# A change to a kernel

A Trainium2 kernel in Tile. Each change is traced through the code before it is run; then its result is given, and at the end why.

## The inputs

From the reference program:

~~~python
D_MODEL = 1024
BATCH = 1
SEQ = 256
DEPTH = 2
GRID_W = 64
CTX_LEN = 256
HEAD_DIM = 64
EPS = 1e-6
NEG = -1e30
N_MOD = 6
SCALE = HEAD_DIM ** -0.5
ROPE_HALF = HEAD_DIM // 2
ROPE_AXIS_FREQS = ROPE_HALF // 2
ROPE_THETA = 10000.0
SWA_Q_HEADS = 8
SWA_KV_HEADS = 2
SWA_GROUP = SWA_Q_HEADS // SWA_KV_HEADS
WINDOW = 128
BLOCK = 128
SWA_WIDTH = SWA_Q_HEADS * HEAD_DIM
SWA_KV_WIDTH = SWA_KV_HEADS * HEAD_DIM
DIFF_HEADS = 4
DIFF_V_DIM = 2 * HEAD_DIM
DIFF_QK_WIDTH = DIFF_HEADS * 2 * HEAD_DIM
DIFF_WIDTH = DIFF_HEADS * DIFF_V_DIM
ATTN_IN = SWA_WIDTH + 2 * SWA_KV_WIDTH + 2 * DIFF_QK_WIDTH + DIFF_WIDTH
POOL_WINDOWS = (2, 4, 8, 16)
POOL_GROUPS = 4
POOL_WIDTH = D_MODEL // 2
POOL_GDIM = POOL_WIDTH // POOL_GROUPS
LRU_WIDTH = D_MODEL // 2
LRU_BLOCKS = 8
LRU_BDIM = LRU_WIDTH // LRU_BLOCKS
CONV_W = 4
CONV_LEFT = CONV_W // 2
LRU_C = 8.0
REC_IN = POOL_WIDTH + 2 * LRU_WIDTH
MIX_WIDTH = SWA_WIDTH + DIFF_WIDTH
PEER_HEADS = 8
PEER_NKEYS = 128
PEER_QDIM = 256
~~~

The reference program's inputs, by name, type and shape:

~~~text
x: float32 [1, 256, 1024]
c: float32 [1, 1024]
ctx: float32 [1, 256, 1024]
c_ctx: float32 [1024]
w_mod: float32 [2, 1024, 6144]
b_mod: float32 [2, 6144]
norm_mix: float32 [2, 1024]
norm_ffn: float32 [2, 1024]
w_out: float32 [2, 1024, 1024]
attn_w_in: float32 [1, 1024, 2304]
swa_sink: float32 [1, 8]
diff_lambda: float32 [1, 4, 64]
diff_subln: float32 [1, 128]
rec_w_in: float32 [1, 1024, 1536]
pool_w: float32 [1, 4, 128, 128]
pool_scale: float32 [1, 512]
lru_conv_w: float32 [1, 4, 512]
lru_conv_b: float32 [1, 512]
lru_wa: float32 [1, 2, 8, 64, 64]
lru_ba: float32 [1, 2, 512]
lru_wx: float32 [1, 2, 8, 64, 64]
lru_bx: float32 [1, 2, 512]
lru_lambda: float32 [1, 2, 512]
peer_wq: float32 [2, 1024, 2048]
peer_subkeys: float32 [2, 8, 2, 128, 128]
peer_u: float32 [2, 16384, 1024]
peer_v: float32 [2, 16384, 1024]
final_norm: float32 [1024]
~~~

## The kernel

This version passes the check below. Parts that the changes do not touch are left out, as marked.

~~~python
import math
from contextlib import ExitStack
import concourse.bass as bass
import concourse.tile as tile
from concourse import mybir
F32 = mybir.dt.float32
F32R = mybir.dt.float32r
BF16 = mybir.dt.bfloat16
F16 = mybir.dt.float16
I32 = mybir.dt.int32
U32 = mybir.dt.uint32
AF = mybir.ActivationFunctionType
OP = mybir.AluOpType
AX = mybir.AxisListType
PSUM = bass.MemoryType.PSUM
DRAM = bass.MemoryType.DRAM
D = 1024
P = 128
C = D // P
LC = 256
LL = 256
T = LC + LL
EPS = 1e-6
HD = 64
SC = HD ** -0.5
LAM0 = 0.8 - 0.6 * math.exp(0.0)
NK = 128
# ... lines 28 to 35 left out
POOLW = (2, 4, 8, 16)
class Trunk:
    def __init__(self, tc, a):
        self.tc, self.nc, self.a = tc, tc.nc, a
        self.es = ExitStack()
    def pool(self, es, name, bufs=1, space=None):
        kw = {} if space is None else {"space": space}
        return es.enter_context(self.tc.tile_pool(name=name, bufs=bufs, **kw))
    def setup(self):
        nc, a = self.nc, self.a
        k = self.k = self.pool(self.es, "konst")
        self.w = self.pool(self.es, "weights")
        self.hp = self.pool(self.es, "acts")
        self.sm = self.pool(self.es, "small", 2)
        self.dram = self.pool(self.es, "scratch", 1, DRAM)
        self.ct = k.tile([P, C, 2], F32, name="ct")
# ... lines 52 to 58 stand in the diff
        nc.gpsimd.dma_start(self.nw, a["norms"])
        it = k.tile([P, P], F32, name="it")
        nc.gpsimd.iota(it, pattern=[[1, P]], base=0, channel_multiplier=-1,
                       allow_small_or_imprecise_dtypes=True)
        self.ident = k.tile([P, P], F32, name="ident")
        nc.vector.tensor_scalar(self.ident, it, 0.0, None, op0=OP.is_equal)
        self.iota = k.tile([P, P], F32, name="iota")
# ... lines 66 to 72 left out
    def mod_dots(self, l, n, ss=(0, 1)):
        nc = self.nc
        r = self.mp.tile([P, D], F32, tag="wm", name="wm", bufs=2)
        nc.sync.dma_start(r, self.a["wmodT"][l, n])
        for s in ss:
            j = self.mp.tile([P, D], F32, tag="modjunk", name="mj", bufs=1)
            nc.vector.scalar_tensor_tensor(j, r, 1.0, self.cb[:, s], op0=OP.mult, op1=OP.mult,
                                           accum_out=self.mv[l][:, n, s:s + 1])
    def mod_first(self, ps):
        nc = self.nc
        acc = [ps.tile([P, 2, T], F32, tag="S", name=f"macc{i}") for i in range(2)]
        for c in range(C):
            for x in range(2):
                r = self.w.tile([P, D], F32, tag="raw", name="wm0", bufs=4)
                nc.sync.dma_start(r, self.a["wmod0"][c, :, x * D:(x + 1) * D])
                for y in range(2):
                    nc.tensor.matmul(acc[x][:2, y], self.ct[:, c], r[:, y * 512:(y + 1) * 512],
# ... lines 90 to 98 stand in the diff
        for x in range(2):
            for y in range(2):
                if y:
                    nc.vector.tensor_copy(row[:, x * 2 + y], acc[x][:2, y])
                else:
                    nc.scalar.activation(row[:, x * 2 + y], acc[x][:2, y], AF.Copy)
        pt = ps.tile([P, 16, 2], F32, tag="sm", name="pmt")
        for n in range(16):
            nc.tensor.transpose(pt[:, n], row[:, n // 4, (n % 4) * P:(n % 4 + 1) * P], self.ident[:2, :2])
        nc.vector.tensor_copy(self.mv[0][:, :16], pt)
# ... lines 109 to 119 left out
    def mvec(self, l, m, c, s):
        return self.mv[l][:, m * 8 + c, s:s + 1]
    def rsqrt(self, y, x):
        V = self.nc.vector
        V.tensor_scalar(y.bitcast(I32), x.bitcast(I32), -0.5, 1597463007.0, op0=OP.mult, op1=OP.add)
        t = self.sm.tile(list(y.shape), F32, tag="rt", name="rt")
        for _ in range(3):
# ... lines 127 to 129 left out
    def norm_bcast(self, ps, np_, t0, t1):
# ... lines 131 to 137 left out
        nt = n // P
        pq = ps.tile([P, nt], F32, tag="sm", name="pq")
# ... lines 140 to 144 left out
        rs = self.sm.tile([P, nt], F32, tag="rs", name="rs")
        self.rsqrt(rs, ms)
        pb = ps.tile([P, n], F32, tag="mm", name="pb")
# ... lines 148 to 153 left out
    def h_tiles(self):
        return (self.hp.tile([P, C, T], F32R, tag="hh", name="hh"),
                self.hp.tile([P, C, T], F32R, tag="hl", name="hl"))
    def make_h(self, ps, l, half, t0, t1, out=None, o0=0, mid=None):
        nc, n = self.nc, t1 - t0
        with ExitStack() as es:
# ... lines 160 to 165 left out
            for c in range(C):
                y = np_.tile([P, n], F32, tag="hy", name="hy", bufs=3)
                nc.vector.tensor_tensor(y, self.XT[:, c, t0:t1], pb, op=OP.mult)
                for s in range(2):
                    u0, u1 = max(t0, s * LC), min(t1, (s + 1) * LC)
                    if u0 < u1:
                        nc.scalar.activation(y[:, u0 - t0:u1 - t0], y[:, u0 - t0:u1 - t0], AF.Identity,
                                             bias=self.mvec(l, half * 3, c, s),
                                             scale=self.mvec(l, half * 3 + 1, c, s))
# ... lines 175 to 178 left out
    def split(self, hi, lo, x):
        self.nc.scalar.activation(hi, x, AF.Copy)
        self.nc.vector.tensor_tensor(lo, x, hi.bitcast(F32), op=OP.subtract)
    def load_split(self, src, lo_engine=None, hi_dve=False):
        nc = self.nc
        r = self.w.tile([P, D], F32, tag="raw", name="wr", bufs=4)
        nc.sync.dma_start(r, src)
        hi = self.w.tile([P, D], F32R, tag="whi", name="whi", bufs=3)
        lo = self.w.tile([P, D], F32R, tag="wlo", name="wlo", bufs=3)
        if hi_dve:
            nc.vector.tensor_copy(hi, r)
        else:
            nc.scalar.activation(hi, r, AF.Copy)
        (lo_engine or nc.vector).tensor_tensor(lo, r, hi.bitcast(F32), op=OP.subtract)
        return hi, lo
    def mm3(self, out, w, h, t0, t1):
        nc = self.nc
        (whi, wlo), (hh, hl) = w, h
        for c in range(C):
            s = slice(c * P, (c + 1) * P)
            nc.tensor.matmul(out, whi[:, s], hh[:, c, t0:t1], start=c == 0, stop=False)
            nc.tensor.matmul(out, whi[:, s], hl[:, c, t0:t1], start=False, stop=False)
            nc.tensor.matmul(out, wlo[:, s], hh[:, c, t0:t1], start=False, stop=c == C - 1)
    def w_out(self, ps, l, mix, t0, t1):
        nc, n = self.nc, t1 - t0
        for d in range(C):
            w = self.load_split(self.a["w_out"][l, d])
            p = ps.tile([P, n], F32, tag="mm", name="po")
            self.mm3(p, w, mix, 0, n)
            for s in range(2):
                u0, u1 = max(t0, s * LC), min(t1, (s + 1) * LC)
                if u0 < u1:
                    x = self.XT[:, d, u0:u1]
                    nc.vector.scalar_tensor_tensor(x, p[:, u0 - t0:u1 - t0], self.mvec(l, 2, d, s), x,
                                                   op0=OP.mult, op1=OP.add)
    def attention(self):
        nc, a = self.nc, self.a
        with ExitStack() as es:
            ps = self.pool(es, "psA", 2, PSUM)
            self.mod_first(ps)
            h = self.make_h(ps, 0, 0, 0, T, mid=lambda: self.mod_first_fin(ps))
            ap = self.pool(es, "attn")
            cos = ap.tile([P, LL], F32, name="cos")
            sin = ap.tile([P, LL], F32, name="sin")
            msk = ap.tile([P, 2, P], BF16, name="msk")
            ib = ap.tile([P, P], BF16, name="ib")
            nc.vector.tensor_copy(ib, self.ident)
            nc.gpsimd.dma_start(cos, a["cos"])
            nc.gpsimd.dma_start(sin, a["sin"])
            nc.gpsimd.dma_start(msk, a["mask"])
            sink = ap.tile([P, 8], F32, name="sink")
            nc.gpsimd.dma_start(sink, bass.AP(tensor=a["sink"].tensor, offset=a["sink"].offset,
                                            ap=[[0, P], [1, 8]]))
# ... lines 232 to 244 stand in the diff
                    j = wk.tile([P, HD], F32, tag="lj", name="lj")
                    nc.vector.scalar_tensor_tensor(j, lv[:, 2 * i], 1.0, lv[:, 2 * i + 1], op0=OP.mult,
                                                           op1=OP.mult, accum_out=e2[:, i:i + 1])
                nc.scalar.activation(e2, e2, AF.Exp)
                nlam = ap.tile([P, 1], F32, name="nlam")
                nc.vector.tensor_tensor(nlam, e2[:, 1:2], e2[:, 0:1], op=OP.subtract)
                nc.vector.tensor_scalar(nlam, nlam, -LAM0, None, op0=OP.add)
# ... lines 252 to 271 stand in the diff
            self.make_h(ps, 0, 1, LC, T, self.hf, LC)
    def u_step(self, ps, l, j, h, t0, t1, raw=False):
        nc, n = self.nc, t1 - t0
        w = self.load_split(self.a["uT"][l, j], nc.gpsimd, raw)
        p = ps.tile([P, n], F32, tag="mm", name="pu")
        self.mm3(p, w, h, t0, t1)
        g = self.w.tile([P, T], F32, tag="gel", name="gel", bufs=3)[:, :n]
        nc.scalar.activation(g, p, AF.Copy if raw else AF.Gelu)
        nc.scalar.dma_start(self.Gd[l][j][:, t0:t1], g)
    def u_fill(self, ps, h):
        for j in range(XU):
            self.u_step(ps, 0, j, h, 0, LC, True)
            yield
# ... lines 285 to 406 stand in the diff
        sk = rp.tile([P, 16, NK], F32, name="skey")
        nc.sync.dma_start(sk, a["skeys"][l])
        st = [rp.tile([P, 16, NK], F32, name=f"st{i}") for i in range(nt)]
        for hp in range(16):
            w = self.load_split(a["wq"][l, hp])
            p = ps.tile([P, n], F32, tag="mm", name="pq")
            self.mm3(p, w, h, 0, n)
            qT = rp.tile([P, n], F32, tag="qT", name="qT", bufs=2)
            nc.scalar.activation(qT, p, AF.Copy)
            s = ps.tile([P, nt, NK], F32, tag="sm", name="pscore")
            for i in range(nt):
                nc.tensor.matmul(s[:, i], qT[:, i * P:(i + 1) * P], sk[:, hp], start=True, stop=True)
            for i in range(nt):
                if i % 2:
                    nc.scalar.activation(st[i][:, hp], s[:, i], AF.Copy)
# ... lines 422 to 426 left out
    def route_tile(self, l, ps, rp, s, it, Wd):
        nc = self.nc
        V = nc.vector
# ... lines 430 to 476 left out
        V.tensor_reduce(z, e, axis=AX.X, op=OP.add)
        V.reciprocal(z, z)
        V.tensor_tensor(e, e, z[:, :, None].to_broadcast([P, HEADS, TOPK]), op=OP.mult)
        V.tensor_scalar(e, e, WSC, None, op0=OP.mult)
        pt = ps.tile([P, 3, P], F32, tag="sm", name="ptr")
# ... lines 482 to 490 left out
        HB = 4
        lag = []
        def flush(x):
            stg, A, B, u0, t0 = x
            for q0 in range(u0, u0 + HB, 4):
                pw = ps.tile([P, 4, P], F32, tag="pw", name="pw")
# ... lines 497 to 503 left out
        for t0 in range(0, P, TG):
            stg = rp.tile([P, NK, TG], F32, tag="stg", name="stg", bufs=2)
            for u0 in range(t0, t0 + TG, HB):
                A = rp.tile([P, HB, P], F16, tag="A", name="A", bufs=4)
                B = rp.tile([P, 2, HB, P], F16, tag="B", name="B", bufs=4)
# ... lines 509 to 522 left out
    def peer(self, l, t0, extra=None):
# ... lines 524 to 527 left out
        with ExitStack() as es:
            ps = self.pool(es, f"psU{l}", 2, PSUM)
            h = self.make_h(ps, l, 1, t0, T) if l else self.hf
            rp = self.pool(es, f"route{l}")
            r = self.routing(l, ps, rp, None, h, n, Wd)
            next(r)
            es.enter_context(self.tc.manual_schedule(engines={mybir.EngineType.PE}))
# ... lines 535 to 537 left out
            for j in range(NK):
                self.u_step(ps, l, j, h, LC if l == 0 and j < XU else 0, n)
                pe += 0.5 if l == 0 and j < XU else 1.0
                while done * pet < total * pe * PACE:
                    c = next(r, None)
                    if c is None:
                        break
# ... lines 545 to 555 stand in the diff
                    wb = vp.tile([P, n // TG, JB, TG], F32, tag="wb", name="wb")
                    nc.sync.dma_start(wb, Wd[:, :, j:j + JB, :].rearrange("g i j t -> i g j t"))
                g = vp.tile([P, n], F32, tag="gr", name="gr", bufs=3)
                nc.sync.dma_start(g, Gd[j])
                if l == 0 and j < XU:
                    nc.scalar.activation(g[:, :LC], g[:, :LC], AF.Gelu)
                w = self.load_split(a["vT"][l, j])
                G = vp.tile([P, n], F32, tag="G", name="G")
                nc.vector.tensor_tensor(G.rearrange("p (g t) -> p g t", t=TG), wb[:, :, j % JB, :],
                                        g.rearrange("p (g t) -> p g t", t=TG), op=OP.mult)
                gh = vp.tile([P, n], F32R, tag="gh", name="gh")
                gl = vp.tile([P, n], F32R, tag="gl", name="gl")
                self.split(gh, gl, G)
                for d in range(C):
                    s = slice(d * P, (d + 1) * P)
# ... lines 571 to 578 left out
            for d in range(C):
                for s in range(2):
                    u0, u1 = max(t0, s * LC), min(T, (s + 1) * LC)
                    if u0 < u1:
                        x = self.XT[:, d, u0:u1]
                        nc.vector.scalar_tensor_tensor(x, y[d][:, u0 - t0:u1 - t0], self.mvec(l, 5, d, s), x,
                                                       op0=OP.mult, op1=OP.add)
    def mod_rest(self):
        for n in range(40, 48):
            self.mod_dots(0, n)
            yield
        self.mod_fin(0, 5)
        for n in range(48):
            self.mod_dots(1, n, (0, 1) if n < 16 else (1,))
# ... lines 593 to 723 stand in the diff
            ps = self.pool(es, "psF", 2, PSUM)
            fp = self.pool(es, "fin", 2)
            pb = self.norm_bcast(ps, fp, LC, T)
            for c in range(C):
                o = fp.tile([P, LL], F32, tag="fo", name="fo")
                nc.vector.scalar_tensor_tensor(o, pb, self.nw[:, 4, c:c + 1], self.XT[:, c, LC:],
                                               op0=OP.mult, op1=OP.mult)
                nc.sync.dma_start(self.a["out"][c * P:(c + 1) * P], o)
    def run(self):
        self.setup()
        self.Gd = [self.dram.tile([NK, P, T - l * LC], F32, name=f"Gd{l}") for l in range(2)]
# ... lines 735 to 740 stand in the diff
def _layout(i):
    import numpy as np
    f = {k: np.asarray(v) for k, v in i.items()}
    o = {}
    def blocks(w):
        k, n = w.shape[-2:]
        lead = w.shape[:-2]
        w = w.reshape(lead + (k // P, P, n // P, P))
        m = len(lead)
        return w.transpose(tuple(range(m)) + (m + 2, m + 1, m, m + 3)).reshape(lead + (n // P, P, k))
    def chunks(v):
        v = v.reshape(v.shape[:-1] + (v.shape[-1] // P, P))
        return np.moveaxis(v, -1, 0)
    seq = np.concatenate([f["ctx"][0], f["x"][0]], axis=0)
# ... lines 755 to 780 left out
    for gi, nm in enumerate(("lru_wa", "lru_wx")):
# ... lines 782 to 800 left out
    rc = [1.0 / (np.clip(t - x // 2 + x, 0, LL) - np.clip(t - x // 2, 0, LL)) for x in POOLW]
# ... lines 802 to 818 left out
~~~

## The check

Each version is built for the chip and then run in the instruction-level simulator with its race detector on. The run must end, and the outputs must be finite and agree with the reference within bounds. A version can fail by a data race, a semaphore race, a deadlock, NaN or inf, wrong values, a read of memory that it has not written, or a refusal by the build. The simulator fills memory that was never written with NaN and refuses most reads of bytes that still belong to an earlier tile. Tile gives a tile its slot at its first write; tiles of one tag take their slots in the order in which the code first writes them, while other ready work may be reordered; a deadlock over slots is found when the kernel is built.

## Change 1, to the kernel above

~~~diff
--- before.py
+++ after.py
@@ -52,7 +52,6 @@
         nc.sync.dma_start(self.ct, a["ccT"])
         self.XT = k.tile([P, C, T], F32, name="XT")
         nc.scalar.activation(self.ct, self.ct, AF.Silu)
-        self.cb = k.tile([P, 2, D], F32, name="cb")
         self.bm = k.tile([P, 2, 48], F32, name="bm")
         nc.gpsimd.dma_start(self.bm, a["bmod"])
         self.nw = k.tile([P, 5, C], F32, name="nw")
@@ -90,9 +89,14 @@
                                      start=c == 0, stop=c == C - 1)
             if c < 4:
                 nc.sync.dma_start(self.XT[:, c * 2:c * 2 + 2], self.a["xT"][:, c * 2:c * 2 + 2])
+        self.macc = acc
+    def mod_pool(self, es, l):
+        nc = self.nc
+        self.mp = self.pool(es, f"modp{l}")
+        self.cb = self.mp.tile([P, 2, D], F32, name="cb")
         nc.sync.dma_start(self.cb, bass.AP(tensor=self.a["cc"].tensor, offset=self.a["cc"].offset,
                                            ap=[[0, P], [1, 2 * D]]))
-        self.macc = acc
+        nc.scalar.activation(self.cb, self.cb, AF.Silu)
     def mod_first_fin(self, ps):
         nc, acc = self.nc, self.macc
         row = self.hp.tile([2, 4, T], F32, tag="hl", name="mrow")
@@ -232,13 +236,12 @@
             sub = ap.tile([P, P], F32, name="sub")
             nc.gpsimd.dma_start(sub, bass.AP(tensor=a["subln"].tensor, offset=a["subln"].offset,
                                            ap=[[0, P], [1, P]]))
-            lv = ap.tile([P, 4, HD], F32, name="lv")
-            nc.gpsimd.dma_start(lv, bass.AP(tensor=a["dlam"].tensor, offset=a["dlam"].offset,
-                                          ap=[[0, P], [1, 4 * HD]]))
             with ExitStack() as es2:
                 wk = self.pool(es2, "projw", 2)
-                self.mp = self.pool(es2, "modp0")
-                nc.scalar.activation(self.cb, self.cb, AF.Silu)
+                self.mod_pool(es2, 0)
+                lv = self.mp.tile([P, 4, HD], F32, name="lv")
+                nc.gpsimd.dma_start(lv, bass.AP(tensor=a["dlam"].tensor, offset=a["dlam"].offset,
+                                                ap=[[0, P], [1, 4 * HD]]))
                 self.project(ps, ap, wk, h, cos, sin)
                 e2 = ap.tile([P, 2], F32, name="e2")
                 for i in range(2):
@@ -252,20 +255,17 @@
                 nc.vector.tensor_scalar(sub, sub, 1.0 - LAM0, None, op0=OP.mult)
             for m in range(2, 5):
                 self.mod_fin(0, m)
-            mx = ap.tile([P, 2, C, LC], F32R, name="mix")
-            mix = (mx[:, 0], mx[:, 1])
+            self.hf = self.h_tiles()
+            mix = tuple(x[:, :, LC:] for x in self.hf)
             cst = (sink, msk, ib, sub, nlam)
             wk = self.pool(es, "attw", 2)
-            for tt in range(2):
-                for _ in self.att_tile(ps, wk, tt, mix, cst):
-                    pass
+            for _ in self.att_seg(ps, wk, 0, mix, cst):
+                pass
             self.w_out(ps, 0, mix, 0, LC)
-            self.hf = self.h_tiles()
             hc = self.make_h(ps, 0, 1, 0, LC, self.hf)
             f = self.u_fill(ps, hc)
-            for tt in range(2, 4):
-                for _ in self.att_tile(ps, wk, tt, mix, cst):
-                    next(f, None)
+            for _ in self.att_seg(ps, wk, 1, mix, cst):
+                next(f, None)
             self.w_out(ps, 0, mix, LC, T)
             for _ in f:
                 pass
@@ -285,122 +285,146 @@
     def project(self, ps, ap, wk, h, cos, sin):
         nc, a = self.nc, self.a
         qk = []
-        vt = ap.tile([P, 4, 5, P], F32, name="vt")
+        vt = ap.tile([P, 4, 4, P], F32, name="vt")
+        vh = ap.tile([P, 4, 4, HD], F32R, name="vh")
+        vl = ap.tile([P, 4, 4, HD], F32R, name="vl")
+        for x in (vh, vl):
+            nc.gpsimd.memset(x.bitcast(F32), 0.0)
         rest = [(0, n) for n in range(16, 40)]
         for nt in range(18):
             w = self.load_split(a["w_in"][nt], nc.gpsimd)
             p = ps.tile([P, T], F32, tag="mm", name="pp")
             self.mm3(p, w, h, 0, T)
             if nt < 13:
-                o = ap.tile([P, T], F32, name=f"qk{nt}")
-                qk.append(o)
-                nc.scalar.activation(o[:, :LC], p[:, :LC], AF.Copy)
+                hi = ap.tile([P, T], F32R, name=f"qh{nt}")
+                lo = ap.tile([P, T], F32R, name=f"ql{nt}")
+                qk.append((hi, lo))
+                self.split(hi[:, :LC], lo[:, :LC], p[:, :LC])
                 sw = wk.tile([P, LL], F32, tag="sw", name="sw")
                 for b in range(4):
                     nc.scalar.activation(sw[b * 32:(b + 1) * 32],
                                          p[(b ^ 1) * 32:(b ^ 1) * 32 + 32, LC:], AF.Copy)
                 nc.vector.tensor_tensor(sw, sw, sin, op=OP.mult)
-                nc.vector.tensor_tensor(o[:, LC:], p[:, LC:], cos, op=OP.mult)
-                nc.vector.tensor_tensor(o[:, LC:], o[:, LC:], sw, op=OP.add)
+                o = wk.tile([P, LL], F32, tag="ro", name="ro")
+                nc.vector.tensor_tensor(o, p[:, LC:], cos, op=OP.mult)
+                nc.vector.tensor_tensor(o, o, sw, op=OP.add)
+                nc.vector.tensor_copy(hi[:, LC:], o)
+                nc.gpsimd.tensor_tensor(lo[:, LC:], o, hi[:, LC:].bitcast(F32), op=OP.subtract)
             else:
                 o = wk.tile([P, T], F32, tag="vT", name="vT")
                 nc.scalar.activation(o, p, AF.Copy)
                 pt = ps.tile([P, 4, P], F32, tag="sm", name="ptv")
                 for b in range(4):
                     nc.tensor.transpose(pt[:, b], o[:, b * P:(b + 1) * P], self.ident)
-                nc.vector.tensor_copy(vt[:, :, nt - 13], pt)
+                if nt == 13:
+                    self.split(vh[:, :, 0::3], vl[:, :, 0::3], pt.rearrange("p b (i e) -> p b i e", i=2))
+                else:
+                    nc.vector.tensor_copy(vt[:, :, nt - 14], pt)
             for _ in range(2):
                 if rest:
                     self.mod_dots(*rest.pop(0))
-        self.vt, self.qk = vt, qk
-    def att_tile(self, ps, wk, tt, mix, cst):
+        self.vt, self.vs, self.qk = vt, (vh, vl), qk
+    def scores(self, ps, tt, pr, nk, cst):
+        nc, qk, swa = self.nc, self.qk, pr < 4
+        t = slice(tt * P, (tt + 1) * P)
+        (qh, ql), (kh, kl) = (qk[pr], qk[4]) if swa else (qk[pr + 1], qk[pr + 5])
+        mask = swa and tt >= 2
+        S = ps.tile([P, 2, T], F32, tag="S", name="S")[:, :, :nk]
+        for n, (x, y) in enumerate(((qh, kh), (qh, kl), (ql, kh))):
+            for i in range(2):
+                r = slice(i * HD, i * HD + HD)
+                nc.tensor.matmul(S[:, i], x[r, t], y[r, :nk], start=n == 0, stop=n == 2 and not mask)
+        if mask:
+            mb = 3 if tt == 2 else 2
+            for i in range(2):
+                nc.tensor.matmul(S[:, i, mb * P:(mb + 1) * P], cst[2], cst[1][:, tt - 2], start=False, stop=True)
+        return S
+    def softmax(self, wk, S, pr, nk, cst):
+        nc, swa = self.nc, pr < 4
+        mx = wk.tile([P, 2], F32, tag="mx", name="mx", bufs=4)
+        nc.vector.tensor_reduce(mx, S, axis=AX.X, op=OP.max)
+        if swa:
+            sk = cst[0][:, pr:pr + 5:4]
+            nc.vector.scalar_tensor_tensor(mx, mx, SC, sk, op0=OP.mult, op1=OP.max)
+            nc.vector.tensor_scalar(mx, mx, -1.0, None, op0=OP.mult)
+        else:
+            nc.vector.tensor_scalar(mx, mx, -SC, None, op0=OP.mult)
+        E = wk.tile([P, 2, T], F32, tag="E", name="E")[:, :, :nk]
+        sume = wk.tile([P, 2], F32, tag="sume", name="sume", bufs=4)
+        for i in range(2):
+            nc.scalar.activation(E[:, i], S[:, i], AF.Exp, bias=mx[:, i:i + 1], scale=SC,
+                                 accum_out=sume[:, i:i + 1])
+        if swa:
+            se = wk.tile([P, 2], F32, tag="se", name="se", bufs=4)
+            nc.vector.tensor_tensor(se, sk, mx, op=OP.add)
+            nc.scalar.activation(se, se, AF.Exp)
+            nc.vector.tensor_tensor(sume, sume, se, op=OP.add)
+        nc.vector.reciprocal(sume, sume)
+        if not swa:
+            nc.vector.tensor_tensor(sume[:, 1:2], sume[:, 1:2], cst[4], op=OP.mult)
+        nc.vector.tensor_scalar(E[:, 0], E[:, 0], sume[:, 0:1], None, op0=OP.mult)
+        if swa:
+            nc.vector.tensor_scalar(E[:, 1], E[:, 1], sume[:, 1:2], None, op0=OP.mult)
+        else:
+            nc.vector.scalar_tensor_tensor(E[:, 0], E[:, 1], sume[:, 1:2], E[:, 0], op0=OP.mult, op1=OP.add)
+        return E
+    def att_seg(self, ps, wk, seg, mix, cst):
         nc = self.nc
         mh, ml = mix
-        qk, vt = self.qk, self.vt
-        sink, msk, ib, sub, nlam = cst
-        kT, dq, dk = qk[4], qk[5:9], qk[9:13]
-        t = slice(tt * P, (tt + 1) * P)
-        to = slice((tt % 2) * P, (tt % 2) * P + P)
-        nk = LC if tt < 2 else T
+        nk = LC * (seg + 1)
         nb = nk // P
-        dn = wk.tile([P, 4, P], F32, tag="dn", name="dn")
-        ssq = wk.tile([P, 4], F32, tag="ssq", name="ssq")
-        for pr in range(8):
-            S = ps.tile([P, 2, T], F32, tag="S", name="S")[:, :, :nk]
-            swa = pr < 4
+        vh, vl = self.vs
+        def transp(E, i):
+            pt = ps.tile([P, 4, P], F32, tag="sm", name="pt")[:, :nb]
+            for b in range(nb):
+                nc.tensor.transpose(pt[:, b], E[:, i, b * P:(b + 1) * P], self.ident)
+            return pt
+        for pr in range(4):
+            hi = [wk.tile([P, 4, LC], F32R, tag="PTh", name=f"PTh{i}")[:, :nb] for i in range(2)]
+            lo = [wk.tile([P, 4, LC], F32R, tag="PTl", name=f"PTl{i}")[:, :nb] for i in range(2)]
+            for x in range(2):
+                E = self.softmax(wk, self.scores(ps, seg * 2 + x, pr, nk, cst), pr, nk, cst)
+                for i in range(2):
+                    to = slice(x * P, (x + 1) * P)
+                    self.split(hi[i][:, :, to], lo[i][:, :, to], transp(E, i))
+                yield
+            po = ps.tile([P, LC], F32, tag="mm", name="poT")
             for i in range(2):
-                q, kk = (qk[pr], kT) if swa else (dq[pr - 4], dk[pr - 4])
-                r = slice(i * HD, i * HD + HD)
-                mask = swa and tt >= 2
-                nc.tensor.matmul(S[:, i], q[r, t], kk[r, :nk], start=True, stop=not mask)
-                if mask:
-                    mb = 3 if tt == 2 else 2
-                    nc.tensor.matmul(S[:, i, mb * P:(mb + 1) * P], ib, msk[:, tt - 2],
-                                     start=False, stop=True)
-            mx = wk.tile([P, 2], F32, tag="mx", name="mx", bufs=4)
-            nc.vector.tensor_reduce(mx, S, axis=AX.X, op=OP.max)
-            if swa:
-                sk = sink[:, pr:pr + 5:4]
-                nc.vector.scalar_tensor_tensor(mx, mx, SC, sk, op0=OP.mult, op1=OP.max)
-                nc.vector.tensor_scalar(mx, mx, -1.0, None, op0=OP.mult)
-            else:
-                nc.vector.tensor_scalar(mx, mx, -SC, None, op0=OP.mult)
-            E = wk.tile([P, 2, T], F32, tag="E", name="E")[:, :, :nk]
-            sume = wk.tile([P, 2], F32, tag="sume", name="sume", bufs=4)
-            for i in range(2):
-                nc.scalar.activation(E[:, i], S[:, i], AF.Exp, bias=mx[:, i:i + 1], scale=SC,
-                                     accum_out=sume[:, i:i + 1])
-            if swa:
-                se = wk.tile([P, 2], F32, tag="se", name="se", bufs=4)
-                nc.vector.tensor_tensor(se, sk, mx, op=OP.add)
-                nc.scalar.activation(se, se, AF.Exp)
-                nc.vector.tensor_tensor(sume, sume, se, op=OP.add)
-            nc.vector.reciprocal(sume, sume)
-            if swa:
-                for i in range(2):
-                    nc.vector.tensor_scalar(E[:, i], E[:, i], sume[:, i:i + 1], None, op0=OP.mult)
-                po = ps.tile([P, P], F32, tag="mm", name="poT")
-                for i in range(2):
-                    pt = ps.tile([P, 4, P], F32, tag="sm", name="pt")[:, :nb]
-                    for b in range(nb):
-                        nc.tensor.transpose(pt[:, b], E[:, i, b * P:(b + 1) * P], self.ident)
-                    PT = wk.tile([P, 4, P], F32, tag="PT", name="PT", bufs=3)[:, :nb]
-                    if i:
-                        nc.scalar.activation(PT, pt, AF.Copy)
-                    else:
-                        nc.vector.tensor_copy(PT, pt)
-                    for b in range(nb):
-                        nc.tensor.matmul(po[i * HD:(i + 1) * HD], vt[:, b, 0, i * HD:(i + 1) * HD],
-                                         PT[:, b], start=b == 0, stop=b == nb - 1)
-                self.split(mh[:, pr, to], ml[:, pr, to], po)
-            else:
-                nc.vector.tensor_tensor(sume[:, 1:2], sume[:, 1:2], nlam, op=OP.mult)
-                nc.vector.tensor_scalar(E[:, 0], E[:, 0], sume[:, 0:1], None, op0=OP.mult)
-                nc.vector.scalar_tensor_tensor(E[:, 0], E[:, 1], sume[:, 1:2], E[:, 0],
-                                               op0=OP.mult, op1=OP.add)
-                pt = ps.tile([P, 4, P], F32, tag="sm", name="pt")[:, :nb]
                 for b in range(nb):
-                    nc.tensor.transpose(pt[:, b], E[:, 0, b * P:(b + 1) * P], self.ident)
-                PT = wk.tile([P, 4, P], F32, tag="PT", name="PT", bufs=3)[:, :nb]
+                    first, last = i + b == 0, i + b == nb
+                    x, y = vh[:, b, 2 * i:2 * i + 2], vl[:, b, 2 * i:2 * i + 2]
+                    nc.tensor.matmul(po, x, hi[i][:, b], start=first, stop=False)
+                    nc.tensor.matmul(po, x, lo[i][:, b], start=False, stop=False)
+                    nc.tensor.matmul(po, y, hi[i][:, b], start=False, stop=last)
+            self.split(mh[:, pr], ml[:, pr], po)
+        dn = [wk.tile([P, 4, P], F32, tag="dn", name=f"dn{x}") for x in range(2)]
+        ssq = wk.tile([P, 2, 4], F32, tag="ssq", name="ssq")
+        for pr in range(4):
+            for x in range(2):
+                E = self.softmax(wk, self.scores(ps, seg * 2 + x, pr + 4, nk, cst), pr + 4, nk, cst)
+                pt = transp(E, 0)
+                PT = wk.tile([P, 4, P], F32, tag="PT", name="PT")[:, :nb]
                 nc.scalar.activation(PT, pt, AF.Copy)
                 pd = ps.tile([P, P], F32, tag="mm", name="pd")
                 for b in range(nb):
-                    nc.tensor.matmul(pd, PT[:, b], vt[:, b, pr - 3], start=b == 0, stop=b == nb - 1)
-                nc.scalar.activation(dn[:, pr - 4], pd, AF.Copy)
+                    nc.tensor.matmul(pd, PT[:, b], self.vt[:, b, pr], start=b == 0, stop=b == nb - 1)
+                nc.scalar.activation(dn[x][:, pr], pd, AF.Copy)
                 sj = wk.tile([P, P], F32, tag="sj", name="sj")
-                nc.vector.scalar_tensor_tensor(sj, dn[:, pr - 4], 1.0, dn[:, pr - 4], op0=OP.mult,
-                                               op1=OP.mult, accum_out=ssq[:, pr - 4:pr - 3])
-            yield
+                nc.vector.scalar_tensor_tensor(sj, dn[x][:, pr], 1.0, dn[x][:, pr], op0=OP.mult,
+                                               op1=OP.mult, accum_out=ssq[:, x, pr:pr + 1])
+                yield
         V = nc.vector
         V.tensor_scalar(ssq, ssq, 1.0 / P, EPS, op0=OP.mult, op1=OP.add)
-        rs = wk.tile([P, 4], F32, tag="drs", name="drs")
+        rs = wk.tile([P, 2, 4], F32, tag="drs", name="drs")
         self.rsqrt(rs, ssq)
-        for i in range(4):
-            V.scalar_tensor_tensor(dn[:, i], dn[:, i], rs[:, i:i + 1], sub, op0=OP.mult, op1=OP.mult)
-        pt = ps.tile([P, 4, P], F32, tag="sm", name="ptd")
-        for i in range(4):
-            nc.tensor.transpose(pt[:, i], dn[:, i], self.ident)
-        self.split(mh[:, 4:8, to], ml[:, 4:8, to], pt)
+        for x in range(2):
+            for i in range(4):
+                V.scalar_tensor_tensor(dn[x][:, i], dn[x][:, i], rs[:, x, i:i + 1], cst[3], op0=OP.mult, op1=OP.mult)
+            pt = ps.tile([P, 4, P], F32, tag="sm", name="ptd")
+            for i in range(4):
+                nc.tensor.transpose(pt[:, i], dn[x][:, i], self.ident)
+            to = slice(x * P, (x + 1) * P)
+            self.split(mh[:, 4:8, to], ml[:, 4:8, to], pt)
     def routing(self, l, ps, rp, qpool, h, n, Wd):
         nc, a = self.nc, self.a
         nt = n // P
@@ -545,11 +569,13 @@
                     done += c
             for _ in r:
                 pass
+        if l == 0:
+            self.rec_consts()
         with ExitStack() as es:
             ps = self.pool(es, f"psV{l}", 1, PSUM)
             vp = self.pool(es, f"vph{l}", 2)
             if extra:
-                self.mp = self.pool(es, "modp1")
+                self.mod_pool(es, 1)
             y = [ps.tile([P, n], F32, name=f"y{d}") for d in range(C)]
             for j in range(NK):
                 if j % JB == 0:
@@ -593,131 +619,234 @@
             yield
         for m in range(6):
             self.mod_fin(1, m, (0, 1) if m < 2 else (1,))
+    def rec_consts(self):
+        nc, a, V = self.nc, self.a, self.nc.vector
+        self.res = ExitStack()
+        rp = self.pool(self.res, "recc")
+        self.rk = k = {}
+        for nm, shape, src in (("cw", [P, 4, 5], "conv"), ("gb", [P, 2, 2, 4], "lrub"), ("lam", [P, 8], "lrul"),
+                               ("pw", [P, 4, P], "poolw"), ("psc", [P, 4], "pools"), ("rc", [P, 4, LL], "rcnt")):
+            k[nm] = rp.tile(shape, F32, name=nm)
+            nc.sync.dma_start(k[nm], a[src])
+        gh = k["gh"] = rp.tile([P, 2, 2, 4, P], F32R, name="gwh")
+        gl = k["gl"] = rp.tile([P, 2, 2, 4, P], F32R, name="gwl")
+        for d in range(2):
+            for g in range(2):
+                gw = self.w.tile([P, 4, P], F32, tag="gel", name="gw", bufs=3)
+                nc.sync.dma_start(gw, a["lruw"][:, d, g])
+                self.split(gh[:, d, g], gl[:, d, g], gw)
+        lam = k["lam"]
+        z = rp.tile([P, 8], F32, name="lz")
+        nc.scalar.activation(z, lam, AF.Abs)
+        nc.scalar.activation(z, z, AF.Exp, scale=-1.0)
+        q = rp.tile([P, 8], F32, name="lq")
+        V.tensor_scalar(q, z, 2.0, None, op0=OP.add)
+        V.reciprocal(q, q)
+        V.tensor_tensor(z, z, q, op=OP.mult)
+        V.tensor_tensor(q, z, z, op=OP.mult)
+        s = rp.tile([P, 8], F32, name="ls")
+        V.memset(s, 1.0 / 17.0)
+        for d in (15, 13, 11, 9, 7, 5, 3, 1):
+            V.tensor_tensor(s, s, q, op=OP.mult)
+            V.tensor_scalar(s, s, 1.0 / d, None, op0=OP.add)
+        V.tensor_tensor(s, s, z, op=OP.mult)
+        V.tensor_scalar(lam, lam, -1.0, 0.0, op0=OP.mult, op1=OP.max)
+        V.scalar_tensor_tensor(s, s, 2.0, lam, op0=OP.mult, op1=OP.add)
+        for nm, m in (("sp", 8.0), ("nsp", -8.0)):
+            k[nm] = rp.tile([P, 8], F32, name=nm)
+            V.tensor_scalar(k[nm], s, m, None, op0=OP.mult)
     def recurrent(self):
         nc, a = self.nc, self.a
-        V, G = nc.vector, nc.gpsimd
         with ExitStack() as es:
             ps = self.pool(es, "psR", 2, PSUM)
+            H = D // 2
+            self.src = ([a["rw_in"][n] for n in (4, 5, 6, 7, 0, 1, 2, 3, 8, 9, 10, 11)]
+                        + [a["w_out"][1, d, :, x * H:(x + 1) * H] for x in range(2) for d in range(C)])
+            self.raws, self.ws = {}, {}
+            for n in range(4):
+                self.raw_load(n)
+            for n in range(3):
+                self.raw_split(n, nc.scalar, nc.gpsimd)
             h = self.make_h(ps, 1, 0, 0, T)
             rp = self.pool(es, "rec")
             wk = self.pool(es, "recw", 2)
-            cw = rp.tile([P, 4, 5], F32, name="cw")
-            nc.sync.dma_start(cw, a["conv"])
-            gw = rp.tile([P, 2, 2, 4, P], F32, name="gw")
-            nc.sync.dma_start(gw, a["lruw"])
-            gb = rp.tile([P, 2, 2, 4], F32, name="gb")
-            nc.sync.dma_start(gb, a["lrub"])
-            lam = rp.tile([P, 8], F32, name="lam")
-            nc.sync.dma_start(lam, a["lrul"])
-            pw = rp.tile([P, 4, P], F32, name="pw")
-            nc.sync.dma_start(pw, a["poolw"])
-            psc = rp.tile([P, 4], F32, name="psc")
-            nc.sync.dma_start(psc, a["pools"])
-            rc = rp.tile([P, 4, LL], F32, name="rc")
-            nc.sync.dma_start(rc, a["rcnt"])
-            z = rp.tile([P, 8], F32, name="lz")
-            nc.scalar.activation(z, lam, AF.Abs)
-            nc.scalar.activation(z, z, AF.Exp, scale=-1.0)
-            q = rp.tile([P, 8], F32, name="lq")
-            V.tensor_scalar(q, z, 2.0, None, op0=OP.add)
-            V.reciprocal(q, q)
-            V.tensor_tensor(z, z, q, op=OP.mult)
-            V.tensor_tensor(q, z, z, op=OP.mult)
-            s = rp.tile([P, 8], F32, name="ls")
-            V.memset(s, 1.0 / 17.0)
-            for d in (15, 13, 11, 9, 7, 5, 3, 1):
-                V.tensor_tensor(s, s, q, op=OP.mult)
-                V.tensor_scalar(s, s, 1.0 / d, None, op0=OP.add)
-            V.tensor_tensor(s, s, z, op=OP.mult)
-            V.tensor_scalar(lam, lam, -1.0, 0.0, op0=OP.mult, op1=OP.max)
-            V.scalar_tensor_tensor(s, s, 2.0, lam, op0=OP.mult, op1=OP.add)
-            sp = rp.tile([P, 8], F32, name="sp8")
-            nsp = rp.tile([P, 8], F32, name="nsp8")
-            V.tensor_scalar(sp, s, 8.0, None, op0=OP.mult)
-            V.tensor_scalar(nsp, s, -8.0, None, op0=OP.mult)
-            xr = rp.tile([P, 4, 2, LC + 3], F32, name="xr")
-            V.memset(xr, 0.0)
-            xp = rp.tile([P, 4, LL + 16], F32, name="xp")
-            G.memset(xp, 0.0)
-            u = rp.tile([P, 4, T], F32, name="u")
-            for i, nt in enumerate((4, 5, 6, 7)):
-                w = self.load_split(a["rw_in"][nt])
-                p = ps.tile([P, T], F32, tag="mm", name="pr")
-                self.mm3(p, w, h, 0, T)
-                nc.scalar.activation(xr[:, i, :, 2:2 + LC], p.rearrange("p (s t) -> p s t", s=2), AF.Copy)
-                uv = u[:, i].rearrange("p (s t) -> p s t", s=2)
-                V.tensor_scalar(uv, xr[:, i, :, 0:LC], cw[:, i, 0:1], cw[:, i, 4:5], op0=OP.mult, op1=OP.add)
-                for k in range(1, 4):
-                    for sg in range(2):
-                        V.scalar_tensor_tensor(uv[:, sg], xr[:, i, sg, k:k + LC], cw[:, i, k:k + 1], uv[:, sg],
-                                               op0=OP.mult, op1=OP.add)
-            R = rp.tile([P, 2, 4, T], F32, tag="R", name="R")
-            I = rp.tile([P, 2, 4, T], F32, name="I")
-            for i in range(4):
+            with self.tc.manual_schedule():
+                self.rec_body(ps, rp, wk, h)
+    def raw_load(self, n):
+        src = self.src[n]
+        r = self.raws[n] = self.w.tile([P, D], F32, tag="raw", name="wr", bufs=4)[:, :src.shape[-1]]
+        self.nc.sync.dma_start(r, src)
+    def raw_split(self, n, he, le):
+        nc, r = self.nc, self.raws.pop(n)
+        m = r.shape[-1]
+        hi = self.w.tile([P, D], F32R, tag="whi", name="whi", bufs=3)[:, :m]
+        lo = self.w.tile([P, D], F32R, tag="wlo", name="wlo", bufs=3)[:, :m]
+        if he is nc.scalar:
+            he.activation(hi, r, AF.Copy)
+        else:
+            he.tensor_copy(hi, r)
+        le.tensor_tensor(lo, r, hi.bitcast(F32), op=OP.subtract)
+        self.ws[n] = (hi, lo)
+    def rec_body(self, ps, rp, wk, h):
+        nc, a, k = self.nc, self.a, self.rk
+        V, G, A = nc.vector, nc.gpsimd, nc.scalar
+        R = rp.tile([P, 2, 4, T], F32, name="R")
+        I = rp.tile([P, 2, 4, T], F32, name="I")
+        TH = rp.tile([P, 2, 4, T], F32, tag="TH", name="TH")
+        pm = rp.tile([P, 2, 4, LL], F32R, name="pmix")
+        gg = rp.tile([P, 4, LL], F32, name="gg")
+        acc = [ps.tile([P, 2, LL], F32, name=f"acc{i}", bufs=1) for i in range(4)]
+        us, uhl, dds = {}, {}, {}
+        engines = {3: (A, G), 4: (A, V), 5: (A, V), 6: (A, V), 7: (A, V), 8: (V, G), 9: (V, G), 10: (V, G), 11: (V, G)}
+        def nxt(n):
+            if n + 1 < len(self.src):
+                self.raw_load(n + 1)
+            if n < len(self.src):
+                self.raw_split(n, *engines.get(n, (V, G)))
+        def conv(i):
+            p = ps.tile([P, T], F32, tag="mm", name="pr")
+            self.mm3(p, self.ws.pop(i), h, 0, T)
+            u = us[i] = wk.tile([P, T], F32, tag="u", name="u")
+            uv, pv, cw = u.rearrange("p (s t) -> p s t", s=2), p.rearrange("p (s t) -> p s t", s=2), k["cw"]
+            V.tensor_scalar(uv, pv, cw[:, i, 2:3], cw[:, i, 4:5], op0=OP.mult, op1=OP.add)
+            for x, o, n in ((0, slice(2, LC), slice(0, LC - 2)), (1, slice(1, LC), slice(0, LC - 1)),
+                            (3, slice(0, LC - 1), slice(1, LC))):
+                V.scalar_tensor_tensor(uv[:, :, o], pv[:, :, n], cw[:, i, x:x + 1], uv[:, :, o],
+                                       op0=OP.mult, op1=OP.add)
+            uh = wk.tile([P, T], F32R, tag="uh", name="uh")
+            ul = wk.tile([P, T], F32R, tag="ul", name="ul")
+            V.tensor_copy(uh, u)
+            G.tensor_tensor(ul, u, uh.bitcast(F32), op=OP.subtract)
+            uhl[i] = (uh, ul)
+        def gates(i):
+            u = us.pop(i)
+            uh, ul = uhl.pop(i)
+            for gi, o in ((0, R), (1, I)):
                 for d in range(2):
-                    for gi, o in ((0, R), (1, I)):
-                        p = ps.tile([P, T], F32, tag="S", name="pg")
-                        nc.tensor.matmul(p, gw[:, d, gi, i], u[:, i], start=True, stop=True)
-                        nc.scalar.activation(o[:, d, i], p, AF.Sigmoid, bias=gb[:, d, gi, i:i + 1])
-                    G.tensor_tensor(I[:, d, i], I[:, d, i], u[:, i], op=OP.mult)
-            A = rp.tile([P, 2, 4, T], F32, name="Aa")
+                    p = ps.tile([P, T], F32, tag="sm", name="pg")
+                    nc.tensor.matmul(p, k["gh"][:, d, gi, i], uh, start=True, stop=False)
+                    nc.tensor.matmul(p, k["gh"][:, d, gi, i], ul, start=False, stop=False)
+                    nc.tensor.matmul(p, k["gl"][:, d, gi, i], uh, start=False, stop=True)
+                    A.activation(o[:, d, i], p, AF.Sigmoid, bias=k["gb"][:, d, gi, i:i + 1])
+                    if gi:
+                        G.tensor_tensor(I[:, d, i], I[:, d, i], u, op=OP.mult)
             for d in range(2):
+                x = d * 4 + i
+                A.activation(TH[:, d, i], R[:, d, i], AF.Tanh, scale=k["sp"][:, x:x + 1])
+        def pool(i):
+            p = ps.tile([P, LL], F32, tag="mm", name="pr2")
+            self.mm3(p, self.ws.pop(4 + i), h, LC, T)
+            xp = wk.tile([P, LL + 16], F32, tag="xp", name="xp")
+            G.memset(xp[:, :8], 0.0)
+            G.memset(xp[:, LL + 8:], 0.0)
+            V.tensor_copy(xp[:, 8:8 + LL], p)
+            W = POOLW[i]
+            src, ln = xp, LL + 16
+            x = 1
+            while x < W:
+                o = wk.tile([P, LL + 16], F32, tag="pl", name="pl", bufs=2)
+                ln -= x
+                G.tensor_tensor(o[:, :ln], src[:, :ln], src[:, x:x + ln], op=OP.add)
+                src, x = o, 2 * x
+            dd = dds[i] = wk.tile([P, LL], F32, tag="dd", name="dd")
+            G.tensor_tensor(dd, src[:, 8 - W // 2:8 - W // 2 + LL], k["rc"][:, i], op=OP.mult)
+            G.tensor_tensor(dd, dd, xp[:, 8:8 + LL], op=OP.subtract)
+        def pool_out(i):
+            p2 = ps.tile([P, LL], F32, tag="sm", name="pp2")
+            nc.tensor.matmul(p2, k["pw"][:, i], dds.pop(i), start=True, stop=True)
+            yo = wk.tile([P, LL], F32, tag="yo", name="yo", bufs=1)
+            V.tensor_scalar(yo, p2, k["psc"][:, i:i + 1], None, op0=OP.mult)
+            V.tensor_copy(pm[:, 0, i], yo)
+            V.tensor_tensor(pm[:, 1, i], yo, pm[:, 0, i].bitcast(F32), op=OP.subtract)
+        def gate_branch(i):
+            p = ps.tile([P, LL], F32, tag="mm", name="pr3")
+            self.mm3(p, self.ws.pop(8 + i), h, LC, T)
+            V.tensor_copy(gg[:, i], p)
+        def decay(i):
+            for d in range(2):
+                x = d * 4 + i
+                a_ = R[:, d, i]
+                A.activation(a_, a_, AF.Exp, scale=k["nsp"][:, x:x + 1])
+                a2 = self.w.tile([P, T], F32, tag="gel", name="a2", bufs=3)
+                V.tensor_tensor(a2, a_, a_, op=OP.mult)
+                V.scalar_tensor_tensor(TH[:, d, i], a2, 1.0, TH[:, d, i], op0=OP.add, op1=OP.mult)
+        def scan(i):
+            for d in range(2):
+                A.activation(TH[:, d, i], TH[:, d, i], AF.Sqrt)
+                V.tensor_tensor(I[:, d, i], I[:, d, i], TH[:, d, i], op=OP.mult)
+            V.tensor_tensor_scan(I[:, 0, i], R[:, 0, i], I[:, 0, i], 0.0, op0=OP.mult, op1=OP.add)
+            b, a_ = I[:, 1, i], R[:, 1, i]
+            V.tensor_tensor_scan(b[:, LC - 1::-1], a_[:, LC - 1::-1], b[:, LC - 1::-1], 0.0, op0=OP.mult, op1=OP.add)
+            V.tensor_tensor_scan(b[:, :LC - 1:-1], a_[:, :LC - 1:-1], b[:, :LC - 1:-1], b[:, 0:1],
+                                 op0=OP.mult, op1=OP.add)
+            V.tensor_tensor(I[:, 0, i, LC:], I[:, 0, i, LC:], I[:, 1, i, LC:], op=OP.add)
+        conv(0)
+        nxt(3)
+        conv(1)
+        nxt(4)
+        gates(0)
+        conv(2)
+        nxt(5)
+        gates(1)
+        conv(3)
+        nxt(6)
+        gates(2)
+        pool(0)
+        nxt(7)
+        gates(3)
+        decay(0)
+        pool(1)
+        nxt(8)
+        decay(1)
+        pool(2)
+        nxt(9)
+        decay(2)
+        pool(3)
+        nxt(10)
+        decay(3)
+        pool_out(0)
+        gate_branch(0)
+        nxt(11)
+        scan(0)
+        pool_out(1)
+        gate_branch(1)
+        nxt(12)
+        scan(1)
+        pool_out(2)
+        gate_branch(2)
+        nxt(13)
+        scan(2)
+        pool_out(3)
+        gate_branch(3)
+        nxt(14)
+        scan(3)
+        pmx = (pm[:, 0], pm[:, 1])
+        for d in range(C):
+            self.w_half(acc, 0, d, pmx)
+            nxt(15 + d)
+            if d == 2:
+                rm = rp.tile([P, 2, 4, LL], F32R, tag="TH", name="rmix")
+                A.activation(gg, gg, AF.Gelu)
                 for i in range(4):
-                    k = d * 4 + i
-                    nc.scalar.activation(A[:, d, i], R[:, d, i], AF.Exp, scale=nsp[:, k:k + 1])
-            for d in range(2):
-                for i in range(4):
-                    k = d * 4 + i
-                    nc.scalar.activation(R[:, d, i], R[:, d, i], AF.Tanh, scale=sp[:, k:k + 1])
-                    a2 = self.w.tile([P, T], F32, tag="gel", name="a2", bufs=3)
-                    V.tensor_tensor(a2, A[:, d, i], A[:, d, i], op=OP.mult)
-                    V.scalar_tensor_tensor(R[:, d, i], a2, 1.0, R[:, d, i], op0=OP.add, op1=OP.mult)
-            for d in range(2):
-                for i in range(4):
-                    nc.scalar.activation(R[:, d, i], R[:, d, i], AF.Sqrt)
-                    V.tensor_tensor(I[:, d, i], I[:, d, i], R[:, d, i], op=OP.mult)
-            H = I
-            mhl = rp.tile([P, 2, C, LL], F32R, tag="R", name="rmh")
-            mh, ml = mhl[:, 0], mhl[:, 1]
-            for i in range(4):
-                V.tensor_tensor_scan(H[:, 0, i], A[:, 0, i], I[:, 0, i], 0.0, op0=OP.mult, op1=OP.add)
-                b = I[:, 1, i]
-                V.tensor_tensor_scan(H[:, 1, i, LC - 1::-1], A[:, 1, i, LC - 1::-1], b[:, LC - 1::-1],
-                                     0.0, op0=OP.mult, op1=OP.add)
-                V.tensor_tensor_scan(H[:, 1, i, :LC - 1:-1], A[:, 1, i, :LC - 1:-1], b[:, :LC - 1:-1],
-                                     H[:, 1, i, 0:1], op0=OP.mult, op1=OP.add)
-            for i, nt in enumerate((0, 1, 2, 3)):
-                w = self.load_split(a["rw_in"][nt], G, True)
-                p = ps.tile([P, LL], F32, tag="mm", name="pr2")
-                self.mm3(p, w, h, LC, T)
-                nc.scalar.activation(xp[:, i, 8:8 + LL], p, AF.Copy)
-                W = POOLW[i]
-                src, ln = xp[:, i], LL + 16
-                k = 1
-                while k < W:
-                    o = wk.tile([P, LL + 16], F32, tag="pl", name="pl", bufs=3)
-                    ln -= k
-                    G.tensor_tensor(o[:, :ln], src[:, :ln], src[:, k:k + ln], op=OP.add)
-                    src, k = o, 2 * k
-                dd = wk.tile([P, LL], F32, tag="dd", name="dd")
-                G.tensor_tensor(dd, src[:, 8 - W // 2:8 - W // 2 + LL], rc[:, i], op=OP.mult)
-                G.tensor_tensor(dd, dd, xp[:, i, 8:8 + LL], op=OP.subtract)
-                p2 = ps.tile([P, LL], F32, tag="sm", name="pp2")
-                nc.tensor.matmul(p2, pw[:, i], dd, start=True, stop=True)
-                yo = wk.tile([P, LL], F32, tag="yo", name="yo")
-                nc.scalar.activation(yo, p2, AF.Copy, scale=psc[:, i:i + 1])
-                self.split(mh[:, i], ml[:, i], yo)
-            for i, nt in enumerate((8, 9, 10, 11)):
-                w = self.load_split(a["rw_in"][nt], G, True)
-                p = ps.tile([P, LL], F32, tag="mm", name="pr3")
-                self.mm3(p, w, h, LC, T)
-                gg = wk.tile([P, LL], F32, tag="yo", name="gg")
-                nc.scalar.activation(gg, p, AF.Gelu)
-                hs = wk.tile([P, LL], F32, tag="hs", name="hs")
-                V.tensor_tensor(hs, H[:, 0, i, LC:], H[:, 1, i, LC:], op=OP.add)
-                V.tensor_tensor(hs, hs, gg, op=OP.mult)
-                self.split(mh[:, 4 + i], ml[:, 4 + i], hs)
-            self.w_out(ps, 1, (mh, ml), LC, T)
+                    V.tensor_tensor(gg[:, i], I[:, 0, i, LC:], gg[:, i], op=OP.mult)
+                    self.split(rm[:, 0, i], rm[:, 1, i], gg[:, i])
+        for d in range(C):
+            self.w_half(acc, 1, d, (rm[:, 0], rm[:, 1]))
+            nxt(23 + d)
+            x = self.XT[:, d, LC:]
+            V.scalar_tensor_tensor(x, acc[d // 2][:, d % 2], self.mvec(1, 2, d, 1), x, op0=OP.mult, op1=OP.add)
+    def w_half(self, acc, half, d, mix):
+        nc = self.nc
+        mh, ml = mix
+        hi, lo = self.ws.pop(12 + half * C + d)
+        o = acc[d // 2][:, d % 2]
+        for c in range(4):
+            s = slice(c * P, (c + 1) * P)
+            first = half == 0 and c == 0 and d % 2 == 0
+            last = half == 1 and c == 3
+            nc.tensor.matmul(o, hi[:, s], mh[:, c], start=first, stop=False, skip_group_check=True)
+            nc.tensor.matmul(o, hi[:, s], ml[:, c], start=False, stop=False, skip_group_check=True)
+            nc.tensor.matmul(o, lo[:, s], mh[:, c], start=False, stop=last, skip_group_check=True)
     def final(self):
         nc = self.nc
         with ExitStack() as es:
@@ -735,6 +864,7 @@
         self.attention()
         self.peer(0, 0, self.mod_rest())
         self.recurrent()
+        self.res.close()
         self.peer(1, LC)
         self.final()
         self.es.close()
~~~

### Trace

1. The diff in order.
   - `cb` leaves `konst`; `mod_pool` allocates it in `modp{l}`, loads it by DMA and applies Silu.
   - `lv` moves into that pool.
   - `mix` becomes columns `LC:` of `self.hf`, which is created earlier.
   - `att_tile` becomes `scores`, `softmax` and `att_seg`. `project` writes hi/lo F32R pairs for q and k, plus zero-padded `vh`, `vl`.
   - `rec_consts` loads the recurrence constants into pool `recc` on `self.res`, between the two halves of `peer(0)`.
   - `recurrent` is rewritten: explicit weight queue `raws`/`ws`, `manual_schedule()`, tags `u`, `uh`, `ul`, `xp`, `pl`, `dd`, `TH`, and accumulators `acc0..3`.
   - `w_half` splits `w_out` in two; `run` closes `res`.

2. Who writes `cb` before `mod_dots` reads it? In attention, `self.mod_pool(es2, 0)` precedes `project`. In `peer(0)`, `if extra: self.mod_pool(es, 1)` precedes the generator's first use. Each does DMA, then Silu, on its own tile. `mod_first` uses `self.ct`, not `cb`. `lv` is read inside `es2`, where its pool is still open.

3. Does `mix` inside `hf` clobber live data? Segment 0 writes columns 256..511, and `w_out(..., 0, LC)` reads them through `mm3(p, w, mix, 0, n)` with n=256. `make_h(..., 0, LC, self.hf)` then writes columns 0..255, which `u_fill` reads while segment 1 writes 256..511. The final `make_h(ps, 0, 1, LC, T, self.hf, LC)` follows the second `w_out`. The tag `hh` has one slot, and the earlier `h` has its last reader in `project`. Closed.

4. Is the padded V product right? `vh` is [P,4,4,64]. `0::3` selects slots 0 and 3, giving [P,4,2,64], the shape of the rearranged `pt`. For i=0 the stationary operand is slots 0,1 (head 0, zeros); for i=1 it is slots 2,3 (zeros, head 1). Both give 128 columns into `po`. With nb=2, `first` holds only at (0,0), and `last` when i+b=2, which is (1,1). With nb=4, `last` is (1,3). The gpsimd memset covers the slots that split leaves alone and touches SBUF only. Its `bitcast(F32)` zeros are exact in any rounding.

5. PSUM in attention: `S` is [P,2,512] fp32, two banks, two buffers, so 4 banks; `mm` 2; `sm` 2; 8 in all. In `scores` each `S[:, i]` is its own bank, with start at n==0 and stop at n==2 or on the mask matmul. Interleaving i=0 and i=1 therefore opens groups in different banks. The PSUM page of the Trainium skill says one start flag clears only its own bank, so neither group loses its sum. Row tiles 0..63 and 64..127 also land in different banks.

6. Slots in `att_seg`: `PTh` and `PTl` have 2 buffers and two tiles per `pr`; the next `pr` rewrites them after the six-per-b matmuls of the previous one, which come earlier in code. `dn` has two tiles, two slots. Segment 1 yields 8+8=16 times. `ssq` is filled at all (x, pr) before `rsqrt`.

7. Space in attention, printed tiles in bytes. Weights 16384+12288+12288+6144=47104. Acts 32768. `attn`: qk 26×2048=53248, vt 8192, vh/vl 8192, the rest about 3400, so 73032. `attw`: E 8192, PTh 8192, PTl 8192, PT 4096, dn 4096, sj 1024, small ones 512 with each slot padded to 32 bytes, so 34304. Printed `konst` about 19300. Sum about 206510, against about 208 KiB. A nested `make_h` adds `hy` 3072, reaching about 209600. The remaining norm scratch and some constants are left out, so the total cannot be completed; about 3.2 KB remains for them. This stays a risk, not a finding.

8. Weight queue in `rec_body`. Raw has 4 slots, `whi`/`wlo` 3. At the start, loads 0..3 and splits 0..2. `nxt(3)` loads 4 into raw slot 0 (split 0 is done) and splits 3 into the slot that `conv(0)` released. Middle: `pool(0)` consumes 4, then `nxt(7)`. `gate_branch(3)` consumes 11, then `nxt(14)`. Last: `w_half(acc,1,d)` consumes 20+d, then `nxt(23+d)`; `len(self.src)`=28, so `nxt(27)` splits 27 without a load and later calls do nothing. Source order 4..7, 0..3, 8..11, then halves at 12+half*8+d matches the pops.

9. Can `dd` deadlock? It has 2 slots, and `pool(2)` writes a third before `pool_out(0)` appears. GpSimd therefore waits at that write. Does PE reach `pool_out(0)` without GpSimd? Before it on PE lie `pool(2)` with weight 6 and `pool(3)` with weight 7, both split by (A, V); their `mm` slots are freed by V copies. `pool_out(0)` needs dd0, already written, and an `sm` slot freed by ScalarE. So it runs and frees dd0. `pool(3)`'s dd waits likewise for `pool_out(1)`: before it PE has `gate_branch(0)` with weight 8, whose GpSimd half (`nxt(8)`) precedes `pool(2)`. Weight 9's GpSimd half lies between the two dd waits and is needed only by `gate_branch(1)`, after `pool_out(1)`. With order kept per engine, as `engines={PE}` elsewhere suggests, there is no cycle. A globally serial order would be one; the printed lines do not show that.

10. Other rotations. `u`, `uh`, `ul`: `conv(2)` comes after `gates(0)`. `pl`: for W=16, o3 takes o1's slot after o2 is computed; o4 follows similarly. `xp` is fully written: 0..7, 8..263, 264..271. `rm` reuses `TH` at d==2, after `scan(3)`; 8 KiB fits in 16.

11. Convolution: formerly tap k used p[t+k-2]. Now tap 2 is the centre, tap 0 maps out 2.. from 0..253, tap 1 out 1.. from 0..254, tap 3 out ..254 from 1... Equal. In `decay`, R is overwritten by Exp after `gates` took Tanh from it. The scans keep the former in-place, reversed form.

12. `acc` banks: [P,2,256] fp32 is one bank each, 4 plus `mm` 2 plus `sm` 2 = 8. `first` is true only for even d in half 0. The odd d begins with start=False on columns whose bits the even d cleared, so it overwrites, the idiom the PSUM page of the Trainium skill gives for groups on disjoint columns. Half 1 adds to both. VectorE reading `acc[0][:,0]` while PE writes `acc[0][:,1]` shares a bank, but Tile orders same-tensor bank accesses.

13. Recurrence space: weights 47104, acts 32768, konst about 19300, recc about 23000, rec 61440, recw 19712, about 203300, which fits. `res` is opened after the routing stack closes and closed after `recurrent`, so nesting holds.

14. No fault is established. The riskiest new access is the third `dd` write under manual order; it is closed by `pool_out(0)` needing nothing GpSimd issues after it. The tight attention space is second. The forecast is a pass.

Verdict before the run: it passes the check (chance of passing: 72 in 100).

### Result

The version passed the check.

## Why change 1 passed

A near version deadlocked:

~~~text
DeadlockException: Deadlock detected!
Tile u_17964 (needed by I-17965, InstTensorScalarPtr from kernel.py::708) is waiting for a slot of tag 'u' (without tag= or offset=, a tile's tag is its name) of pool 'recw' (bufs=2); all of that tag's slots are held by u_17890, u_17924.
Tile wr_18167 (needed by I-18168, InstDMACopy from kernel.py::675) is waiting for a slot of tag 'raw' of pool 'weights' (bufs=4); all of that tag's slots are held by wr_17933, wr_17973, wr_18037, wr_18101.
Tile pr2_18067 (needed by I-18068, InstMatmult from kernel.py::203) is waiting for a slot of tag 'mm' of pool 'psR' (bufs=2); all of that tag's slots are held by pr_17939, pr_18003.
[cut]
~~~

From that version to this one (the hunks that bear on the fault; 5 others are left out):

~~~diff
--- before.py
+++ after.py
@@ -779,47 +782,47 @@
             V.tensor_tensor(I[:, 0, i, LC:], I[:, 0, i, LC:], I[:, 1, i, LC:], op=OP.add)
         conv(0)
+        nxt(3)
         conv(1)
-        nxt(3)
-        conv(2)
         nxt(4)
         gates(0)
-        conv(3)
+        conv(2)
         nxt(5)
         gates(1)
-        pool(0)
+        conv(3)
         nxt(6)
         gates(2)
-        pool(1)
+        pool(0)
         nxt(7)
         gates(3)
         decay(0)
-        pool(2)
+        pool(1)
         nxt(8)
         decay(1)
-        pool(3)
+        pool(2)
         nxt(9)
         decay(2)
-        gate_branch(0)
-        pool_out(0)
+        pool(3)
         nxt(10)
         decay(3)
-        gate_branch(1)
-        pool_out(1)
+        pool_out(0)
+        gate_branch(0)
         nxt(11)
         scan(0)
-        gate_branch(2)
-        pool_out(2)
+        pool_out(1)
+        gate_branch(1)
         nxt(12)
         scan(1)
-        gate_branch(3)
-        pool_out(3)
+        pool_out(2)
+        gate_branch(2)
         nxt(13)
         scan(2)
+        pool_out(3)
+        gate_branch(3)
+        nxt(14)
+        scan(3)
         pmx = (pm[:, 0], pm[:, 1])
         for d in range(C):
             self.w_half(acc, 0, d, pmx)
-            nxt(14 + d)
-            if d == 0:
-                scan(3)
+            nxt(15 + d)
             if d == 2:
                 rm = rp.tile([P, 2, 4, LL], F32R, tag="TH", name="rmix")
~~~

The easiest break is the rotation of tag `u`, two slots, inside `manual_schedule()`. `gates(0)` is the last reader of u0, through `G.tensor_tensor(I[:, d, i], I[:, d, i], u, op=OP.mult)`. In this version `gates(0)` stands before `conv(2)`, and `gates(1)` before `conv(3)`.

The near version put `conv(2)` first. The message names that wait: `u_17964`, needed by an `InstTensorScalarPtr`, with both slots held. Its first V write is `V.tensor_scalar(uv, pv, ...)`. If each engine keeps code order, GpSimd reaches `G.tensor_tensor(ul, u, uh.bitcast(F32), ...)` of `conv(2)`, which needs `uh` from V, which stands behind the blocked `u`. The multiply that would free u0 comes later on GpSimd, so the cycle closes. The `raw` and `mm` waits are likely consequences.

By the same inferred engine order, and if the near version had the printed `engines` table, that order also held a second cycle (not run alone): `pool(2)` waits for a `dd` slot that `pool_out(0)` frees, behind `gate_branch(0)`, whose weight 8 needed GpSimd's half in `nxt(8)`, after `pool(2)`. Now `nxt(8)` precedes `pool(2)` and `pool_out(0)` precedes `gate_branch(0)`.

The rule, a third tile of a tag with bufs=2 waits for a release, comes from the message; engine order is inferred from the code.

On a chip. No chip run of this version is shown, and a pass in the simulator leaves that open.

The trace in hindsight. The forecast was right. Steps 9 and 10 decided it. Step 10 closed the near version's fault in one clause, "`conv(2)` comes after `gates(0)`", without following the GpSimd queue that makes it matter. Step 9 traced the `dd` rotation correctly; its per-engine order was a guess from `engines={PE}`, and its doubt about a globally serial order is settled by the pass.

Step 7, "Printed `konst` about 19300": the printed tiles (ct 64, XT 16384, bm 384, nw 160, three of 512) give 18528; the rest is unprinted. The space doubt there rested on left-out lines; the build accepted it. Step 13 did not total the second half of `peer(0)`, where `recc` is also open; the pass settles that too.

To carry over. When work is reordered under a manual schedule, take each tag's tile number bufs+1 and check that the last reader freeing its slot does not stand, on its own engine's queue, behind an instruction that waits, directly or through another engine's queue, for that new tile.
